# A change to a kernel

A Trainium2 kernel in Tile. Each change is traced through the code before it is run; then its result is given, and at the end why.

## The inputs

From the reference program:

~~~python
D_MODEL = 1024
BATCH = 1
SEQ = 1024
DEPTH = 2
DEC_BATCH = 1
DEC_SEQ = 64
PAST_LEN = 1024
CHUNK = 64
N_EVEN = (DEPTH + 1) // 2
N_ODD = DEPTH // 2
D_POOL = D_MODEL // 2
POOL_WINDOWS = (2, 4, 8, 16)
N_POOL_GROUPS = len(POOL_WINDOWS)
POOL_GROUP = D_POOL // N_POOL_GROUPS
POOL_STATE = max(POOL_WINDOWS) - 1
D_RNN = D_MODEL // 2
N_RNN_BLOCKS = 8
RNN_BLOCK = D_RNN // N_RNN_BLOCKS
CONV_WIDTH = 4
RG_C = 8.0
HEAD_DIM = 64
N_Q_HEADS = D_MODEL // HEAD_DIM
N_KV_HEADS = 4
GROUP = N_Q_HEADS // N_KV_HEADS
WINDOW = 128
N_MEM = 256
N_MEM_HEADS = 4
MEM_HEAD_DIM = D_MODEL // N_MEM_HEADS
D_FF = 4 * D_MODEL
EPS = 1e-6
NEG_INF = -1e30
kernel_name = 'hybrid_stream_pool_rglru_swa_step'
~~~

The reference program's inputs, by name, type and shape:

~~~text
x_prompt: float32 [1, 1024, 1024]
x_sample: float32 [1, 64, 1024]
state_pool: float32 [1, 1, 15, 512]
state_conv: float32 [1, 1, 3, 512]
state_lru: float32 [1, 1, 512]
cache_swa_k: float32 [1, 1, 128, 4, 64]
cache_swa_v: float32 [1, 1, 128, 4, 64]
cache_mem_k: float32 [2, 1, 256, 4, 256]
cache_mem_v: float32 [2, 1, 256, 4, 256]
mem_prompt: float32 [1, 256, 1024]
norm_mix: float32 [2, 1024]
norm_cross: float32 [2, 1024]
norm_mem: float32 [2, 1024]
norm_mlp: float32 [2, 1024]
norm_final: float32 [1024]
w_in_even: float32 [1, 1024, 1536]
conv_w: float32 [1, 4, 512]
conv_b: float32 [1, 512]
w_rg_a: float32 [1, 8, 64, 64]
b_rg_a: float32 [1, 512]
w_rg_x: float32 [1, 8, 64, 64]
b_rg_x: float32 [1, 512]
rg_lambda: float32 [1, 512]
pool_w: float32 [1, 4, 128, 128]
pool_scale: float32 [1, 512]
w_out_even: float32 [1, 1024, 1024]
w_qkv_odd: float32 [1, 1024, 1536]
attn_sinks: float32 [1, 16]
w_o_odd: float32 [1, 1024, 1024]
w_mq: float32 [2, 1024, 1024]
w_mk: float32 [2, 1024, 1024]
w_mv: float32 [2, 1024, 1024]
w_mo: float32 [2, 1024, 1024]
w_up: float32 [2, 1024, 4096]
w_down: float32 [2, 4096, 1024]
~~~

## The kernel

This version passes the check below. Parts that the changes do not touch are left out, as marked.

~~~python
from contextlib import ExitStack
import concourse.bass as bass
import concourse.tile as tile
from concourse import mybir
from concourse.masks import make_identity
F32 = mybir.dt.float32
F32R = mybir.dt.float32r
AF = mybir.ActivationFunctionType
OP = mybir.AluOpType
AX = mybir.AxisListType
D = 1024
KC = D // 128
NT1 = 512
NT2 = 576
T = NT1 + NT2
WIDTH = (NT1, NT2)
START = (0, NT1)
BLOCKS = (((0, 512),), ((0, 288), (288, 288)))
NFF = 32
EPS = 1e-6
NCOL = 9
G_MIX, G_CROSS, G_MEM, G_MLP, G_FIN = 0, 2, 4, 6, 8
V_CONVW, V_CONVB, V_BA, V_BX, V_LAM, V_PSC, V_SCONV, V_SLRU, V_SPOOL = 0, 4, 5, 6, 7, 8, 9, 12, 13
NV = 28
RW = (512, 580)
HALVES = [range(4), range(4, 8)]
U11, U21, U22, T1, T2, T3, T4, U12 = range(8)
S1, S2, S3, S4 = range(4)
SEVEN = [
# ... lines 30 to 37 left out
TH = T // 2
def body(ctx, tc, I, O):
    nc = tc.nc
    act, dve, pool, pe = nc.scalar, nc.vector, nc.gpsimd, nc.tensor
    PSUM = bass.MemoryType.PSUM
    def dram(t, offset, ap):
        return bass.AP(tensor=t.tensor, offset=t.offset + offset, ap=ap)
    def f32(ap):
        return ap.bitcast(F32)
    const = ctx.enter_context(tc.tile_pool(name="const", bufs=1))
    xpool = ctx.enter_context(tc.tile_pool(name="xp", bufs=1))
    wst = ctx.enter_context(tc.tile_pool(name="wst", bufs=3))
    wpp = ctx.enter_context(tc.tile_pool(name="wpp", bufs=3))
    hpp = ctx.enter_context(tc.tile_pool(name="hpp", bufs=8))
    nrm = ctx.enter_context(tc.tile_pool(name="nrm", bufs=1))
    scr = ctx.enter_context(tc.tile_pool(name="scr", bufs=1, space=bass.MemoryType.DRAM))
    ps_mm = ctx.enter_context(tc.tile_pool(name="ps_mm", bufs=2, space=PSUM))
    ps_s = ctx.enter_context(tc.tile_pool(name="ps_s", bufs=4, space=PSUM))
    ps_t = ctx.enter_context(tc.tile_pool(name="ps_t", bufs=2, space=PSUM))
    def bank(p, tag):
        return p.tile([128, 512], F32, tag=tag, name=tag)
    def mm_bank():
        return bank(ps_mm, "mm")
    def s_bank():
        return bank(ps_s, "s")
    def t_bank():
        return bank(ps_t, "t")
    def cols(w, c0, n, k0=0, nk=KC):
        ncols = w.shape[-1]
        return [(slice(0, 128), None, dram(w, k0 * 128 * ncols + c0, [[ncols, 128], [128 * ncols, nk], [1, n]]))]
    def q_cols(w, p, g):
        ncols = w.shape[-1]
        return [(slice(0, 128), h, dram(w, (8 * p + 4 * h + g) * 64, [[ncols, 128], [128 * ncols, KC], [1, 64]]))
                for h in range(2)]
    def o_rows(w, n):
        ncols = w.shape[-1]
        out = []
        for h in range(2):
            for p in range(2):
                src = dram(w, (8 * p + 4 * h) * 64 * ncols + n * 128, [[ncols, 64], [64 * ncols, 4], [1, 128]])
                out.append((slice(64 * h, 64 * h + 64), p, src))
        return out
# ... lines 80 to 86 left out
    def plan_dense(w, order, tag):
        for n in order:
            plan.append(((tag, n), "n", cols(w, n * 128, 128)))
    IN_ORDER = [4, 8, 0, 5, 9, 1, 6, 10, 2, 7, 3, 11]
    def plan_cross(l):
        for s in range(2):
            plan_dense(I["w_mq"][l], range(8), ("mq", l, s))
            plan_dense(I["w_mo"][l], range(8), ("mo", l, s))
# ... lines 95 to 99 left out
                def quarter(c, r):
                    return dram(w, (4 * g + r) * 128 * D + c * 512, [[D, 128], [256 * D, 2], [1, 512]])
# ... lines 102 to 117 left out
    sums = [[scr.tile([128, 2, 2, 512], F32, name=f"sums{l}_{g}") for g in range(8)] for l in range(2)]
# ... lines 119 to 133 left out
    class Weights:
        def __init__(self):
            self.loaded, self.split, self.used = 0, 0, 0
            self.stage, self.tiles = {}, {}
            self.staged, self.more = 0, None
            self.stop, self.room = stops[0], 3
            self.turn = 0
        def load(self):
            if self.loaded >= self.stop or self.staged >= self.room:
                return False
            key, kind, pieces = plan[self.loaded][:3]
            self.staged += 1
            st = wst.tile([128, 1024], F32, tag="st", name="st")
            for rows, part, src in pieces:
                if kind == "n":
                    dst = st.rearrange("p (k n) -> p k n", n=128)
                elif kind == "d":
                    dst = st.rearrange("p (k n) -> p k n", n=256)
                elif kind == "s":
                    dst = st.rearrange("p (k n) -> p k n", n=512)
                elif kind == "q":
                    dst = st.rearrange("p (k h n) -> p k h n", h=2, n=64)[:, :, part]
                else:
                    dst = st.rearrange("p (q k n) -> p q k n", q=2, n=128)[rows, part]
                nc.sync.dma_start(dst, src)
            if kind == "s":
                self.combine(st, *plan[self.loaded][3:])
            self.stage[self.loaded] = st
            self.loaded += 1
            return True
        def combine(self, st, more, keep):
            for op, src in more:
# ... lines 166 to 168 left out
                for i in range(2):
                    if tag == "sx":
                        t = self.more.tile([128, 512], F32, tag=f"sx{i}", name=f"sx{i}", bufs=1)
                    else:
                        t = nrm.tile([128, NT2], F32, tag=tag if tag == "rb" else ("ss", "sq")[i], name="sx",
# ... lines 174 to 185 left out
        def do_split(self):
            st = self.stage.pop(self.split)
            key, kind = plan[self.split][:2]
            if kind == "s" and key[3] < 5:
                wt = self.more.tile([128, 2, 1024], F32R, tag="wd", name="wd", bufs=5)
            else:
                wt = wpp.tile([128, 2, 1024], F32R, tag="wp", name="wp")
            act.activation(wt[:, 0], st, AF.Copy)
            dve.tensor_tensor(wt[:, 1], st, f32(wt[:, 0]), OP.subtract)
            self.tiles[self.split] = wt
            self.staged -= 1
            self.split += 1
        def ahead(self, n=2):
            while self.split < min(self.used + n, self.stop):
                while self.load():
                    pass
                if plan[self.split][1] == "s" and self.more is None:
                    return
                self.do_split()
            while self.load():
                pass
        def resume(self, l, room):
            self.stop, self.room = (stops + [len(plan)])[l + 1], room
        def get(self, key):
            assert plan[self.used][0] == key, (plan[self.used][0], key)
            if self.used not in self.tiles:
                self.ahead()
            wt = self.tiles.pop(self.used)
            self.used += 1
            n = {"d": 256, "s": 512}.get(plan[self.used - 1][1], 128)
            return wt.rearrange("p a (k n) -> p a k n", n=n)
    W = Weights()
    def product(ps, small, big, in_order=False):
        terms = small + big
        for i, (a, b) in enumerate(terms):
            m = pe.matmul(ps, a, b, start=i == 0, stop=i == len(terms) - 1)
            if in_order:
                tc.keep_in_program_order(m)
    def dense(ps, wt, c0, nk, rhs, order=None):
        terms = []
        for ks in order or [range(nk)]:
            small, big = [], []
            for k in ks:
                h, l = rhs(k)
                wh, wl = wt[:, 0, k, c0:c0 + 128], wt[:, 1, k, c0:c0 + 128]
                small += [(wl, h), (wh, l)]
                big.append((wh, h))
            terms += small + big
        product(ps, terms, [])
    def split(h, l, src, on_act=True):
        if on_act:
            act.activation(h, src, AF.Copy)
        else:
            dve.tensor_copy(h, src)
        dve.tensor_tensor(l, src, f32(h), OP.subtract)
    class Pair:
        def __init__(self, whole=True):
            self.h, self.l = [], []
            if whole:
                self.more()
                self.more()
        def more(self):
            self.h.append(hpp.tile([128, 4, NT2], F32R, tag="hp", name="hpH"))
            self.l.append(hpp.tile([128, 4, NT2], F32R, tag="hp", name="hpL"))
        def at(self, c, c0=0, n=None, rows=slice(0, 128)):
            n = NT2 - c0 if n is None else n
            return (self.h[c // 4][rows, c % 4, c0:c0 + n], self.l[c // 4][rows, c % 4, c0:c0 + n])
        def rhs(self, c0, n):
            return lambda k: self.at(k, c0, n)
    ident = const.tile([128, 128], F32, name="ident")
    make_identity(nc, ident)
    ones = const.tile([128, 1], F32, name="ones")
    dve.memset(ones, 1.0)
    mhalf = const.tile([128, 8], F32, name="mhalf")
    dve.memset(mhalf, -0.5)
    gcol = const.tile([128, KC, NCOL], F32, name="gcol")
    vcol = const.tile([128, 4, NV], F32, name="vcol")
    sink = const.tile([128, 2, 8], F32, name="sink")
    nsink = const.tile([128, 2, 8], F32, name="nsink")
    x = [[xpool.tile([128, WIDTH[s]], F32, name=f"x{s}_{c}") for c in range(KC)] for s in range(2)]
    class Norm:
        def __init__(self, s, g, pair=True, plain=False):
            self.s, self.g, self.plain = s, g, plain
            self.n = WIDTH[s]
            self.rc = self.rb = None
            self.count = 0
            self.pair = Pair() if pair and not plain else None
            self.out = None if pair else [hpp.tile([128, 4, NT2], F32, tag="hp", name="yT") for _ in range(2)]
            if pair or plain:
                self.ss = nrm.tile([128, NT2], F32, tag="ss", name="ss", bufs=1)
            else:
                self.ss = hpp.tile([128, 4, NT2], F32, tag="hp", name="ssT")[:, 0]
        def chunk(self, c):
            xc, n = x[self.s][c], self.n
            g = gcol[:, c, self.g:self.g + 1]
            if self.plain:
                pass
            elif self.pair is not None:
                h, l = self.pair.at(c, 0, n)
                act.activation(h, xc, AF.Copy, scale=g)
                dve.scalar_tensor_tensor(l, xc, g, f32(h), OP.mult, OP.subtract)
            else:
                act.activation(self.out[c // 4][:, c % 4, :n], xc, AF.Copy, scale=g)
            self.count += 1
            if self.count == 1:
                act.activation(self.ss[:, :n], xc, AF.Square)
            else:
                sq = nrm.tile([128, NT2], F32, tag="sq", name="sq", bufs=1)
                act.activation(sq[:, :n], xc, AF.Square)
                dve.tensor_tensor(self.ss[:, :n], self.ss[:, :n], sq[:, :n], OP.add)
        def columns(self, bank=t_bank):
            if self.rc is not None:
                return
            n = self.n
            nb = (n + 127) // 128
            ps = bank()
            for b in range(nb):
                m = min(128, n - 128 * b)
                pe.matmul(ps[:m, b:b + 1], self.ss[:, 128 * b:128 * b + m], ones, start=True, stop=True)
            self.rc = nrm.tile([128, 8], F32, tag="rc", name="rc", bufs=2)
            rc = self.rc
            for m, b0, b1 in ((128, 0, 4), (64, 4, nb)):
                if b1 > b0:
                    dve.tensor_scalar(rc[:m, b0:b1], ps[:m, b0:b1], 1.0 / D, EPS, op0=OP.mult, op1=OP.add)
                    pool.tensor_tensor(rc[:m, b0:b1], rc[:m, b0:b1], mhalf[:m, b0:b1], OP.pow)
        def rows(self, bank=t_bank):
            if self.rb is not None:
                return
            self.columns(bank)
            n = self.n
            self.rb = nrm.tile([128, NT2], F32, tag="rb", name="rb", bufs=2)
            ps = bank()
            for b in range(4):
                pe.transpose(ps[:, 128 * b:128 * b + 128], self.rc[:, b:b + 1].to_broadcast([128, 128]), ident)
            act.activation(self.rb[:, :512], ps, AF.Copy)
            if n > 512:
                ps = bank()
                pe.transpose(ps[:, :64], self.rc[:64, 4:5].to_broadcast([64, 128]), ident[:64, :64])
                act.activation(self.rb[:, 512:n], ps[:, :64], AF.Copy)
    def load_vectors(p):
        v1 = p.tile([NCOL, D], F32, name="v1")
        for i, nm in ((G_MEM, "norm_mem"), (G_MIX, "norm_mix"), (G_CROSS, "norm_cross"), (G_MLP, "norm_mlp")):
            pool.dma_start(v1[i:i + 2], I[nm])
        pool.dma_start(v1[G_FIN:G_FIN + 1], I["norm_final"][None, :])
        v2 = p.tile([NV, 512], F32, name="v2")
# ... lines 331 to 334 left out
        raw = p.tile([128, 16], F32, name="sinks")
# ... lines 336 to 341 left out
        ps = t_bank()
        for c in range(KC):
            pe.transpose(ps[:, c * NCOL:(c + 1) * NCOL], v1[:, c * 128:(c + 1) * 128], ident[:NCOL, :NCOL])
        dve.tensor_copy(gcol.rearrange("p a b -> p (a b)"), ps[:, :KC * NCOL])
        ps = t_bank()
        for c in range(4):
            pe.transpose(ps[:, c * NV:(c + 1) * NV], v2[:, c * 128:(c + 1) * 128], ident[:NV, :NV])
        dve.tensor_copy(vcol.rearrange("p a b -> p (a b)"), ps[:, :4 * NV])
    def load_x(s):
# ... lines 351 to 353 left out
        for b in range(4):
            if b % 2 == 0:
                t = hpp.tile([128, 4, NT2], F32, tag="hp", name="xn").rearrange("p a b -> p (a b)")
            nat.append(t[:, b % 2 * D:b % 2 * D + D])
            pool.dma_start(nat[b], xp[START[s] + 128 * b:START[s] + 128 * b + 128, :])
        if s:
            t = hpp.tile([128, 4, NT2], F32, tag="hp", name="xn").rearrange("p a b -> p (a b)")
            nat.append(t[:, :D])
            pool.dma_start(nat[4][:64], xs)
        yield
        for c in range(KC):
            ps = t_bank()
            for b in range(4):
                pe.transpose(ps[:, 128 * b:128 * b + 128], nat[b][:, c * 128:(c + 1) * 128], ident)
            act.activation(x[s][c][:, :512], ps, AF.Copy)
            if s:
                ps = s_bank()
                pe.transpose(ps[:, :64], nat[4][:64, c * 128:(c + 1) * 128], ident[:64, :64])
                dve.tensor_copy(x[s][c][:, 512:], ps[:, :64])
            yield
    kvd = {}
    def memory_load(p):
        mn = p.tile([128, 2, D], F32, name="memn")
        gm = p.tile([2, D], F32, name="memg")
        nc.sync.dma_start(gm, I["norm_mem"])
        nc.sync.dma_start(mn[:, 0], I["mem_prompt"][0, :128])
        W.load()
        nc.sync.dma_start(mn[:, 1], I["mem_prompt"][0, 128:])
        W.load()
        ps = t_bank()
        for c in range(KC):
            pe.transpose(ps[:, 2 * c:2 * c + 2], gm[:, c * 128:(c + 1) * 128], ident[:2, :2])
        gT = p.tile([128, KC, 2], F32, name="memgT")
        dve.tensor_copy(gT.rearrange("p a b -> p (a b)"), ps[:, :2 * KC])
        banks = [t_bank(), t_bank(), s_bank(), s_bank()]
        for b in range(2):
            for c in range(KC):
                at = 256 * (c % 2) + 128 * b
                pe.transpose(banks[c // 2][:, at:at + 128], mn[:, b, c * 128:(c + 1) * 128], ident)
        return mn, banks, gT
    def factors(p, mn):
        ms = p.tile([128, 2], F32, name="mems")
        junk = hpp.tile([128, 4, NT2], F32, tag="hp", name="junk").rearrange("p a b -> p (a b)")[:, :D]
        for b in range(2):
            act.activation(junk, mn[:, b], AF.Square, accum_out=ms[:, b:b + 1])
        dve.tensor_scalar(ms, ms, 1.0 / D, EPS, op0=OP.mult, op1=OP.add)
        pool.tensor_tensor(ms, ms, mhalf[:, :2], OP.pow)
        rb = p.tile([128, 256], F32, name="memrb")
        ps = mm_bank()
        for b in range(2):
            pe.transpose(ps[:, 128 * b:128 * b + 128], ms[:, b:b + 1].to_broadcast([128, 128]), ident)
        act.activation(rb, ps[:, :256], AF.Copy)
        return ms, rb
    def memory_kv(p, mn, banks, gT):
        mT = p.tile([128, KC, 256], F32, name="memT")
        for l in range(2):
            mh = p.tile([128, KC, 256], F32R, tag="mh", name="mh", bufs=1)
            ml = p.tile([128, KC, 256], F32R, tag="ml", name="ml", bufs=1)
            for c in range(KC):
                g = gT[:, c, l:l + 1]
                src = mT[:, c] if l else banks[c // 2][:, 256 * (c % 2):256 * (c % 2) + 256]
                act.activation(mh[:, c], src, AF.Copy, scale=g)
                dve.scalar_tensor_tensor(ml[:, c], src, g, f32(mh[:, c]), OP.mult, OP.subtract)
                if l == 0 and c % 2:
                    dve.tensor_copy(mT[:, c - 1:c + 1].rearrange("p a b -> p (a b)"), banks[c // 2])
            if l == 0:
                ms, rb = factors(p, mn)
            for j in range(4):
                kT = p.tile([128, 2, 256], F32, tag="kT", name="kT", bufs=2)
                nat = p.tile([128, 2, 256], F32, tag="mnat", name="mnat", bufs=3)
                for c in range(2):
                    wt = W.get(("mk", l, 2 * j + c))
                    ps = mm_bank()
                    dense(ps[:, :256], wt, 0, KC, lambda k: (mh[:, k], ml[:, k]))
                    dve.tensor_tensor(kT[:, c], ps[:, :256], rb, OP.mult)
                    W.ahead()
                pt = t_bank()
                for m in range(2):
                    for c in range(2):
                        pe.transpose(pt[:, (2 * m + c) * 128:(2 * m + c + 1) * 128], kT[:, c, m * 128:(m + 1) * 128],
                                     ident)
                act.activation(nat.rearrange("p a b -> p (a b)"), pt, AF.Copy)
                pool.dma_start(O["mem_k_p"][l, 0, :, j, :].rearrange("(m p) d -> p m d", p=128), nat)
                kvd[l, 0, j] = scr.tile([128, 2, 256], F32, name=f"kT{l}_{j}")
                pool.dma_start(kvd[l, 0, j], kT)
                nat = p.tile([128, 2, 256], F32, tag="mnat", name="mnat", bufs=3)
                pv = [s_bank(), s_bank()]
                for i in range(2):
                    wt = W.get(("mv", l, j, i))
                    for b in range(2):
                        for k in range(4):
                            h, lo = (t[:, 4 * i + k, b * 128:b * 128 + 128] for t in (mh, ml))
                            terms = ((lo, wt[:, 0, k]), (h, wt[:, 1, k]), (h, wt[:, 0, k]))
                            for t, (x_, w_) in enumerate(terms):
                                pe.matmul(pv[b][:, :256], x_, w_, start=i + k + t == 0, stop=i + k + t == 6)
                    W.ahead()
                for b in range(2):
                    act.activation(nat[:, b], pv[b][:, :256], AF.Copy, scale=ms[:, b:b + 1])
                pool.dma_start(O["mem_v_p"][l, 0, :, j, :].rearrange("(m p) d -> p m d", p=128), nat)
                kvd[l, 1, j] = scr.tile([128, 2, 256], F32, name=f"v{l}_{j}")
                pool.dma_start(kvd[l, 1, j], nat)
                yield
    class Mixer:
        def __init__(self, p, queue):
            self.p, self.queue, self.owner = p, queue, {}
            self.y, self.jobs, self.open = [None, None], [[], []], [True, False]
            pwH = p.tile([128, 4, 128], F32R, name="pwH")
            pwL = p.tile([128, 4, 128], F32R, name="pwL")
            st = hpp.tile([128, 4, NT2], F32, tag="hp", name="gst")[:, :, :128]
# ... lines 463 to 466 left out
            for gi, nm in enumerate(("w_rg_a", "w_rg_x")):
                gH = p.tile([128, 4, 128], F32R, name=f"gwH{gi}")
                gL = p.tile([128, 4, 128], F32R, name=f"gwL{gi}")
                st = hpp.tile([128, 4, NT2], F32, tag="hp", name="gst")[:, :, :128]
# ... lines 471 to 476 left out
            self.inv = p.tile([128, 16], F32, name="inv")
            pool.iota(self.inv, pattern=[[1, 16]], base=1, channel_multiplier=0, allow_small_or_imprecise_dtypes=True)
            self.invc = p.tile([128, 4, 16], F32, name="invc")
# ... lines 480 to 483 left out
            self.tail_x = p.tile([128, 4, 3], F32, name="tail_x")
            self.tail_p = p.tile([128, 4, 15], F32, name="tail_p")
            self.tail_h = p.tile([128, 4], F32, name="tail_h")
            self.state = p.tile([128, 2, 4, 19], F32, name="state")
        def decay(self):
            p = self.p
            lam = vcol[:, :, V_LAM]
            t = p.tile([128, 8, 4], F32, name="dec")
# ... lines 492 to 494 left out
            dve.tensor_scalar(pos, pos, 0.0, None, op0=OP.max)
            act.activation(e, ab, AF.Exp, scale=-1.0)
            dve.tensor_scalar(z, e, 2.0, None, op0=OP.add)
            dve.reciprocal(z, z)
# ... lines 499 to 506 left out
            self.c8 = p.tile([128, 2, 4], F32, name="c8")
            dve.tensor_scalar(self.c8[:, 0], s, -8.0, None, op0=OP.mult)
            dve.tensor_scalar(self.c8[:, 1], s, 8.0, None, op0=OP.mult)
        def pieces(self, s):
            return ((0, 512, 0),) if s == 0 else ((0, 512, 0), (512, 64, 1))
        def scaled(self, dst, pad, s, b, ps, rb):
            b0, bn = b
            for o, n, q in self.pieces(s):
                lo, hi = max(o, b0), min(o + n, b0 + bn)
                if lo < hi:
                    at = lo + pad * (q + 1)
                    dve.tensor_tensor(dst[:, at:at + hi - lo], ps[:, lo - b0:hi - b0], rb[:, lo:hi], OP.mult)
        def tile_of(self, tag, width, job):
            old = self.owner.setdefault(tag, [])
            while len(old) >= 2 and not old[-2].done:
                self.queue.step()
            old.append(job)
            return self.p.tile([128, width], F32, tag=tag, name=tag, bufs=2)
        def project(self, s, norm):
            rb = None
            for idx, n in enumerate(IN_ORDER):
# ... lines 528 to 558 left out
        def out_pair(self, s):
            if self.y[s] is None:
                self.y[s] = Pair()
            return self.y[s]
        def gap(self, s, t, pad):
            return [(t[:, o + pad * q:o + pad * q + n], o, n) for o, n, q in self.pieces(s)]
        def rnn_chunk(self, s, c, U, job):
# ... lines 566 to 576 left out
            xc = p.tile([128, 580], F32, tag="xc", name="xc", bufs=1)
# ... lines 578 to 584 left out
            xh = p.tile([128, 580], F32R, tag="xh", name="xh", bufs=1)
            xl = p.tile([128, 580], F32R, tag="xl", name="xl", bufs=1)
# ... lines 587 to 590 left out
            for gi, nm in enumerate("ri"):
                g = p.tile([128, 580], F32, tag="gate" + nm, name="gate" + nm, bufs=1)
# ... lines 593 to 600 left out
            a = p.tile([128, 580], F32, tag="a", name="a", bufs=1)
            t = p.tile([128, 580], F32, tag="t", name="t", bufs=1)
# ... lines 603 to 611 left out
            h = p.tile([128, 580], F32, tag="h", name="h", bufs=1)
# ... lines 613 to 624 left out
            G = job.gate
# ... lines 626 to 635 left out
        def pool_chunk(self, s, g, U):
            p = self.p
            if s == 0:
                L = 527
                dve.memset(U[:, 0:15], 0.0)
                dve.tensor_copy(self.tail_p[:, g], U[:, 512:527])
            else:
                L = 606
# ... lines 644 to 648 left out
            for k in range(g + 1):
                nxt = p.tile([128, 606], F32, tag=f"A{k % 2}", name=f"A{k % 2}", bufs=1)
# ... lines 651 to 656 left out
            d = p.tile([128, NT2], F32, tag="d", name="d", bufs=1)
# ... lines 658 to 666 left out
            dh = p.tile([128, 580], F32R, tag="xh", name="dh", bufs=1)
            dl = p.tile([128, 580], F32R, tag="xl", name="dl", bufs=1)
# ... lines 669 to 683 left out
        def states(self):
            p = self.p
            for q, suffix in ((0, "p"), (1, "s")):
                ps = t_bank()
                for c in range(4):
                    pe.transpose(ps[:19, c * 128:(c + 1) * 128], self.state[:, q, c], ident)
                o = p.tile([19, 512], F32, tag="so", name="so", bufs=1)
                act.activation(o, ps[:19], AF.Copy)
                pool.dma_start(O["pool_" + suffix][0, 0], o[0:15])
                pool.dma_start(O["conv_" + suffix][0, 0], o[15:18])
                pool.dma_start(O["lru_" + suffix][0], o[18:19])
# ... lines 695 to 697 left out
        def __init__(self):
            self.jobs = []
        def add(self, job):
            self.jobs.append(job)
        def step(self, n=1):
            for _ in range(n):
                for job in list(self.jobs):
                    said = next(job.gen, "end")
                    if said == "end":
                        job.done = True
                        self.jobs.remove(job)
                    if said is None:
                        break
        def drain(self):
            while self.jobs:
                self.step()
# ... lines 714 to 726 left out
    def cross(l, s, norm, p, then):
# ... lines 728 to 730 left out
        def load_kv(j, which, q):
            if j < 4 and q <= s:
                tag = "kv"[which] + str(q)
                t = p.tile([128, 2, 2, 256], F32R, tag=tag, name=tag, bufs=2 - q)
                st = p.tile([128, 2, 256], F32, tag="kvst", name="kvst", bufs=2)
# ... lines 736 to 750 left out
        def query(j):
            qh = p.tile([128, 2, NT2], F32R, tag="qh", name="qh", bufs=1)
            ql = p.tile([128, 2, NT2], F32R, tag="ql", name="ql", bufs=1)
            for c in range(2):
# ... lines 755 to 763 left out
                for b0, bn, ps in pss:
                    q32 = p.tile([128, 512], F32, tag="q32", name="q32", bufs=1)
# ... lines 766 to 774 left out
        def scores(j):
            qh, ql = st["q", j]
            ps_of = []
            for q, bl in groups:
# ... lines 779 to 789 left out
                mx = p.tile([128, 2], F32, tag="mx", name="mx", bufs=3)
                sm = p.tile([128, 2], F32, tag="sm", name="sm", bufs=3)
                pr = p.tile([128, 2, 256], F32, tag="pr", name="pr", bufs=3)
# ... lines 793 to 800 left out
        def flip(j):
            prs = st.pop(("p", j))
            t = p.tile([128, 2, 2, NT2], F32R, tag="tp", name="tp", bufs=1)
# ... lines 804 to 814 left out
        def values(j):
# ... lines 816 to 831 left out
            if s:
# ... lines 833 to 843 left out
                o32 = p.tile([128, 2, 2, 64], F32, tag="o32", name="o32", bufs=1)
# ... lines 845 to 868 left out
    def fetch_u(us, p, m, g):
        ur = p.tile([128, 2, TH], F32, tag="ur", name="ur", bufs=3)
        nc.sync.dma_start(ur, us[g][:, SEVEN[m][1]])
        return ur
    def load_u(us, p, m, g, ur=None):
        ur = fetch_u(us, p, m, g) if ur is None else ur
        t = hpp.tile([128, 4, NT2], F32R, tag="hp", name="uhl").rearrange("p a b -> p (a b)")
        h, lo = (t[:, 2 * TH * i:2 * TH * i + 2 * TH] for i in range(2))
        split(h, lo, ur.rearrange("p a b -> p (a b)"))
        return t[:, :4 * TH].rearrange("p (i k t) -> p i k t", i=2, k=2)
    def gains(s, g, raw, c):
        h = WIDTH[s] // 2
        for t in range(2):
            act.activation(raw[f"B{c // 4 + 1}{t + 1}"][:, c % 4], x[s][c][:, t * h:t * h + h], AF.Copy,
                           scale=gcol[:, c, g:g + 1])
    def operands(s, g, nm, raw, ops, alloc):
        h = WIDTH[s] // 2
        def scaled(dst, k0, t):
            if alloc is not None:
                factor = nm.rb[:, t * h:t * h + h].unsqueeze(1).to_broadcast([128, 4, h])
                dve.tensor_tensor(dst, dst, factor, OP.mult)
                return
            for c in range(4):
                dve.scalar_tensor_tensor(dst[:, c], x[s][k0 + c][:, t * h:t * h + h], gcol[:, k0 + c, g:g + 1],
                                         nm.rb[:, t * h:t * h + h], OP.mult, OP.mult)
        def parts(b):
            if b not in ops:
                ops[b] = alloc(b)
            split(ops[b][:, 0], ops[b][:, 1], raw[b])
# ... lines 898 to 925 left out
    WT = dict(zip((1, 2, 3, 4, 5, 6, 7), ("A11", "A12", "S4", "A22", "S1", "S2", "S3")))
    BT = dict(zip((1, 2, 3, 4, 5, 6, 7), ("B11", "B21", "B22", "T4", "T1", "T2", "T3")))
    STREAM = ["A22", "A11", "S2", "S1", "A12", "S3", "S4"]
    class Up:
# ... lines 930 to 953 left out
        def load(self, k, odd):
            if k < len(self.streams):
                st = wst.tile([128, 1024], F32, tag="st", name="st")
                w, n = I["w_up"][self.l], 2 * self.streams[k] + odd
                nc.sync.dma_start(st.rearrange("p (k n) -> p k n", n=128), cols(w, n * 128, 128)[0][2])
                self.st[k, odd] = st
        def weights(self, w):
# ... lines 961 to 966 left out
            if len(self.wp) == j:
                if j % 2 == 0:
                    self.pair = wpp.tile([128, 2, 1024], F32R, tag="wp", name="wp") if j < 6 else self.one
# ... lines 970 to 988 left out
        def first(self, n):
            if n == 5:
                self.load(0, 1)
                self.load(0, 0)
                self.load(1, 1)
            if n >= 5:
                for i in [i for i in sorted(self.at) if i <= 0]:
                    while self.at[i] and (self.at[i][0] // 2 <= n - 5 or n == 7):
                        self.weights(self.at[i].pop(0))
        def run(self, ops, bufs, us, hook):
            banks, cs, done = {}, {}, set()
            def add(to, a, b, op=OP.add):
                dve.tensor_tensor(to, b, a, op)
# ... lines 1002 to 1010 left out
            def finish(r):
# ... lines 1012 to 1014 left out
                if not sums_of_u:
                    sums_of_u.extend(nrm.tile([128, NT2], F32, tag=tag, name=tag, bufs=1) for tag in ("ss", "sq"))
# ... lines 1017 to 1056 left out
    def mlp(l, back, nm, last):
        g = G_MLP + l
        up = Up(l)
        us = [scr.tile([128, 7, 2, TH], F32, name=f"u{l}_{i}") for i in range(8)]
        def wide(name, dtype=F32):
            return hpp.tile([128, 4, NT2], dtype, tag="hp", name=name).rearrange("p a b -> p (a b)")
        def raws(s):
            h = WIDTH[s] // 2
            pairs = [t[:, :8 * h].rearrange("p (i c t) -> p i c t", i=2, c=4) for t in map(wide, ("rc", "ra", "rb"))]
            raw = {b: pairs[i // 2][:, i % 2] for i, b in enumerate(("T1", "T2", "B11", "B12", "B22", "B21"))}
            raw["T4"] = raw["B11"]
            return raw
        def operand(b):
            return wide(b, F32R).rearrange("p (i k t) -> p i k t", i=2, k=4)
        with phase(f"mlp{l}") as outer:
            up.one = outer.tile([128, 2, 512], F32R, name="wp7")
            one = outer.tile([128, 1152], F32, name="uC2")
            held = ExitStack()
            p = held.enter_context(phase(f"up{l}"))
            ops = [{b: p.tile([128, 2, 4, 256], F32R, name=f"{b}_{l}") for b in BT.values()}, {}]
# ... lines 1077 to 1080 left out
            def then(n):
                for _ in range(3):
                    next(make, None)
                if n == 5:
                    assert next(make, None) is None
                    raw1.update(raws(1))
                    for c in range(5):
                        gains(1, g, raw1, c)
                if n >= 5:
                    gains(1, g, raw1, n)
                up.first(n)
# ... lines 1092 to 1173 left out
    class Window:
        def __init__(self, p):
            self.p = p
            self.k = [[p.tile([128, 128 + NT2], F32R, name=f"k{i}_{a}") for i in range(2)] for a in range(2)]
            self.vz = [p.tile([128, 2, 2, 192], F32R, name=f"vz{b}") for b in range(7)]
            for t in self.vz:
                dve.memset(f32(t[:, :, :, 64:128]), 0.0)
            self.bd = [p.tile([128, 2, 128], F32R, name=f"bd{b}") for b in range(3)]
            for t in self.bd:
                dve.memset(f32(t), 0.0)
            self.ck = [p.tile([128, 2, 128], F32R, name=f"ck{a}") for a in range(2)]
        def block(self, b):
            return self.vz[b % 5 if b < 8 else 5 + b // 10]
        def put(self, b, src, rows=slice(0, 128), which=slice(0, 2)):
            at = slice(0, 3, 2) if which == slice(0, 2) else slice(2 * which.start, 2 * which.start + 1)
            h, l = (self.block(b)[rows, part].rearrange("p i (a d) -> p i a d", d=64)[:, :, at] for part in range(2))
            split(h, l, src[rows, :, which])
        def caches(self):
# ... lines 1192 to 1195 left out
            kn = p.tile([128, 256], F32, tag="nat", name="nat", bufs=1)
            pool.dma_start(kn, ck.rearrange("m k d -> m (k d)"))
            vm = cv.rearrange("m k d -> m (k d)")
            vn = p.tile([128, 256], F32, tag="nat", name="nat", bufs=1)
# ... lines 1200 to 1202 left out
            vn = p.tile([128, 256], F32, tag="nat", name="nat", bufs=1)
# ... lines 1204 to 1212 left out
        def project(self, s, norm):
# ... lines 1214 to 1222 left out
            for i in range(4):
# ... lines 1224 to 1233 left out
                wide = p.tile([128, 64 + NT2], F32, tag="r", name="kv32", bufs=2)
# ... lines 1235 to 1272 left out
            for pg in range(8):
                wt = W.get((("q", s), pg))
                for b0, bn in (((0, 512),), ((0, 320), (320, 256)))[s]:
                    ps = mm_bank()
                    dense(ps[:, :bn], wt, 0, KC, norm.pair.rhs(b0, bn))
                    q32 = p.tile([128, 512], F32, tag="q32", name="q32", bufs=1)
# ... lines 1279 to 1287 left out
        def store(self, ps, nm):
            p = self.p
            nat = p.tile([128, 256], F32, tag="nat", name="nat", bufs=1)
            act.activation(nat, ps[:, :256], AF.Copy)
            pool.dma_start(O[nm + "_p"][0, 0].rearrange("m k d -> m (k d)"), nat)
            nat = p.tile([128, 256], F32, tag="nat", name="nat", bufs=1)
            act.activation(nat[:64], ps[:64, 256:512], AF.Copy)
            pool.dma_start(O[nm + "_s"][0, 0, 64:128].rearrange("m k d -> m (k d)"), nat[:64])
        def queries(self, tiles, i):
            return tiles[i].rearrange("p a b -> p (a b)").rearrange("p (n g t) -> p n g t", g=4, t=64)
        def turns(self, n):
            return (0, 1) if n % 2 == 0 else (1, 0)
        def valid(self, n):
            return ((128, 192), (0, 64)) if n == 0 else ((64, 192), (64, 192)) if n == 1 else ((0, 192), (0, 192))
        def value_blocks(self, n):
            if n == 16:
                return 9, 10, 10, 9
            if n == 0:
                return None, None, 0, 0
            return n // 2 - 1 + n % 2, n // 2, n // 2 + n % 2, n // 2 - 1 if n > 1 else None
# ... lines 1308 to 1322 left out
        def maxima(self, j):
            n, i, p = j["n"], j["i"], self.p
            mx, es = (p.tile([128, 4], F32, tag=nm, name=nm, bufs=3) for nm in ("mx", "es"))
            cs = slice(4 * i, 4 * i + 4)
            for f, (lo, hi) in enumerate(self.valid(n)):
                dve.tensor_reduce(mx[:, 2 * f:2 * f + 2], j["s"][f][:, :, lo:hi], axis=AX.X, op=OP.max, negate=True)
            dve.tensor_tensor(mx, mx, nsink[:, n % 2, cs], OP.min)
            dve.tensor_tensor(es, mx, sink[:, n % 2, cs], OP.add)
            j["mx"], j["es"] = mx, es
        def exponentials(self, j):
            n, p = j["n"], self.p
            pr = p.tile([128, 2, 384], F32, tag="pr", name="pr", bufs=2)
            sm = p.tile([128, 4], F32, tag="sm", name="sm", bufs=3)
            for f, (lo, hi) in enumerate(self.valid(n)):
                if n == 1:
                    act.activation(pr[:, :, 192 * f:192 * f + 64], j["s"][f][:, :, lo:lo + 64], AF.Copy, scale=0.0)
                for gp in range(2):
                    c = 2 * f + gp
# ... lines 1341 to 1344 left out
        def factors(self, j):
            if "factors" in j:
                return
            j["factors"] = True
            dve.tensor_tensor(j["sm"], j["sm"], j["es"], OP.add)
            dve.reciprocal(j["sm"], j["sm"])
        def normalise(self, j):
            if "normal" in j:
                return
            j["normal"] = True
            for f, (lo, hi) in enumerate(self.valid(j["n"])):
                part = j["pr"][:, :, 192 * f + lo:192 * f + hi]
                by = j["sm"][:, 2 * f:2 * f + 2].unsqueeze(2).to_broadcast([128, 2, hi - lo])
                pool.tensor_tensor(part, part, by, OP.mult)
        def flip(self, j):
            n, pr = j["n"], j["pr"]
            if n:
                j["big"] = t_bank()
                for f in range(2):
                    for gp in range(2):
                        c0 = 256 * f + 128 * gp
                        pe.transpose(j["big"][:, c0:c0 + 128], pr[:, gp, 256 * f:256 * f + 128], ident)
            j["small"] = mm_bank()
            for gp in range(2):
                pe.transpose(j["small"][:, 128 * gp:128 * gp + 128], pr[:, gp, 128:256], ident)
        def spread(self, j):
            n, i = j["n"], j["i"]
            t = hpp.tile([128, 4, NT2], F32R, tag="hp", name="probs").rearrange("p a b -> p (a b)")
            th, tl = t[:, :768], t[:, 768:1536]
            j["th"], j["tl"] = th, tl
            act.activation(th[:, 512:768], j["small"][:, :256], AF.Copy)
            if n:
                act.activation(th[:, :512], j["big"], AF.Copy)
            blocks = self.value_blocks(n)
            for f, a in enumerate(self.turns(n)):
                if blocks[2 + f] is not None:
                    rows = slice(64 * f, 64 * f + 64)
                    src = self.block(blocks[2 + f])[rows, :, i, 128 * a:128 * a + 64]
                    dst = self.bd[2 if n == 16 else n % 2][rows, :, 64 * a:64 * a + 64]
                    if f:
                        dve.tensor_copy(dst, src)
                    else:
                        act.activation(dst, src, AF.Copy)
        def rest(self, j):
            dve.tensor_tensor(j["tl"][:, 512:768], j["small"][:, :256], f32(j["th"][:, 512:768]), OP.subtract)
            if j["n"]:
                dve.tensor_tensor(j["tl"][:, :512], j["big"], f32(j["th"][:, :512]), OP.subtract)
        def values(self, j):
# ... lines 1393 to 1395 left out
            def add(vh, vl, ts):
                few.extend([(vl, th[:, ts]), (vh, tl[:, ts])])
                most.append((vh, th[:, ts]))
            bd = self.bd[2 if n == 16 else n % 2]
            add(bd[:, 0], bd[:, 1], slice(512, 768))
            for f, a in enumerate(self.turns(n)):
                if n:
                    v, cs = self.block(blocks[f]), slice(64 * a, 64 * a + 128)
                    add(v[:, 0, i, cs], v[:, 1, i, cs], slice(256 * f, 256 * f + 256))
            j["o"] = mm_bank()
            product(j["o"][:, :256], few, most)
        def result(self, j, part):
            n, i = j["n"], j["i"]
            c0 = 64 * (n - 8 * (n >= 8))
            if len(self.o.h) <= i:
                self.o.more()
            h, l = (t[i][:, :, c0:c0 + 64] for t in (self.o.h, self.o.l))
            src = j["o"][:, :256].rearrange("p (g t) -> p g t", g=4)
            if part == 0:
                act.activation(h, src, AF.Copy)
            else:
                dve.tensor_tensor(l, src, f32(h), OP.subtract)
        def start(self, s):
            chunks = [4, 5, 6, 7, 0, 1, 2, 3] if s == 0 else list(range(8, 17))
            self.jobs = [dict(n=n, i=i) for i in range(2) for n in chunks]
            self.o = Pair(False)
        def step(self, t):
            def at(k):
                return [self.jobs[t - k]] if 0 <= t - k < len(self.jobs) else []
# ... lines 1425 to 1446 left out
        def attend(self):
            with tc.manual_schedule():
                for t in range(2, len(self.jobs) + 3):
                    self.step(t)
    def prepared(s, g, plain=False):
        norm = Norm(s, g, plain=plain)
        for c in range(KC):
            norm.chunk(c)
        norm.rows()
        return norm
    def phase(name):
        return tc.tile_pool(name=name, bufs=1, reuse_waits="tile")
    def store_y(norm, bank):
        s = norm.s
        norm.columns(bank)
        nb = 4 + s
        ys = []
        for b in range(nb):
            if b % 2 == 0:
                t = hpp.tile([128, 4, NT2], F32, tag="hp", name="ysb").rearrange("p a b -> p (a b)")
            ys.append(t[:, b % 2 * D:b % 2 * D + D])
        for h in range(2):
            for b in range(nb):
                m = 128 if b < 4 else 64
                y = ys[b]
                pt = s_bank()
                for c in range(4):
                    pe.transpose(pt[:m, c * 128:(c + 1) * 128], norm.out[h][:, c, b * 128:b * 128 + m], ident)
                if (b + h) % 2 == 0:
                    act.activation(y[:m, 512 * h:512 * h + 512], pt[:m], AF.Copy, scale=norm.rc[:m, b:b + 1])
                else:
                    dve.tensor_scalar(y[:m, 512 * h:512 * h + 512], pt[:m], norm.rc[:m, b:b + 1], None, op0=OP.mult)
                dst = O["y_sample"][0] if b == 4 else O["y_prompt"][0, START[s] + 128 * b:START[s] + 128 * b + 128]
                nc.sync.dma_start(dst[:, 512 * h:512 * h + 512], y[:m, 512 * h:512 * h + 512])
    def main():
        with phase("memory") as p:
            mem = memory_load(p)
# ... lines 1484 to 1491 left out
            assert not todo
        norm = prepared(0, G_MIX)
        with phase("mixer") as p:
            q = Queue()
            mx = Mixer(p, q)
            first = mx.project(0, norm)
            for _ in IN_ORDER[1:]:
                next(first)
                q.step(5)
            next(first)
            norm = prepared(1, G_MIX)
            q.step(5)
            second = mx.project(1, norm)
            for _ in range(3):
                next(second)
# ... lines 1507 to 1517 left out
        for l in range(2):
            if l == 1:
                with phase("window") as p:
                    win = Window(p)
                    win.caches()
                    win.project(0, norms[0])
                    win.attend()
                    norm = prepared(1, G_MIX + 1)
                    project_back(0, ("wo", 0), win.o, order=HALVES, spare=4)
                    win.project(1, norm)
                    win.attend()
                    c1 = prepared(0, G_CROSS + 1)
                    project_back(1, ("wo", 1), win.o, order=HALVES, spare=2)
            with phase(f"cross{l}") as p:
# ... lines 1532 to 1534 left out
                back = cross(l, 1, nexts[0], p, lambda: nexts.append(prepared(0, G_MLP + l, True)))
            norms = [None, None]
            def last(s):
                if s > l:
                    while True:
                        yield
                norms[s] = Norm(s, G_FIN, pair=False) if l else Norm(s, G_MIX + 1)
                for c in range(4, 8):
                    norms[s].chunk(c)
                for c in range(4):
                    yield
                    norms[s].chunk(c)
                if l:
                    store_y(norms[s], s_bank)
                else:
                    norms[s].rows(s_bank)
            mlp(l, back, nexts[1], last)
    main()
_INS = ['x_prompt', 'x_sample', 'state_pool', 'state_conv', 'state_lru', 'cache_swa_k', 'cache_swa_v', 'cache_mem_k',
        'cache_mem_v', 'mem_prompt', 'norm_mix', 'norm_cross', 'norm_mem', 'norm_mlp', 'norm_final', 'w_in_even',
        'conv_w', 'conv_b', 'w_rg_a', 'b_rg_a', 'w_rg_x', 'b_rg_x', 'rg_lambda', 'pool_w', 'pool_scale', 'w_out_even',
        'w_qkv_odd', 'attn_sinks', 'w_o_odd', 'w_mq', 'w_mk', 'w_mv', 'w_mo', 'w_up', 'w_down']
_OUTS = [('y_prompt', (1, 1024, 1024)), ('y_sample', (1, 64, 1024)), ('pool_p', (1, 1, 15, 512)),
# ... lines 1558 to 1561 left out
def kernel(**inputs):
# ... lines 1563 to 1567 left out
    for name in _INS:
        a = _np.ascontiguousarray(inputs[name])
        arrays[f"in_{name}_dram"] = a
        ins[name] = nc.dram_tensor(f"in_{name}_dram", a.shape, mybir.dt.from_np(a.dtype), kind="ExternalInput").ap()
    for name, shape in _OUTS:
        outs[name] = nc.dram_tensor(f"out_{name}_dram", shape, F32, kind="ExternalOutput").ap()
# ... lines 1574 to 1578 left out
~~~

## The check

Each version is built for the chip and then run in the instruction-level simulator with its race detector on. The run must end, and the outputs must be finite and agree with the reference within bounds. A version can fail by a data race, a semaphore race, a deadlock, NaN or inf, wrong values, a read of memory that it has not written, or a refusal by the build. The simulator fills memory that was never written with NaN and refuses most reads of bytes that still belong to an earlier tile. Tile gives a tile its slot at its first write; tiles of one tag take their slots in the order in which the code first writes them, while other ready work may be reordered; a deadlock over slots is found when the kernel is built.

## Change 1, to the kernel above

~~~diff
--- before.py
+++ after.py
@@ -375,16 +375,16 @@
     def memory_load(p):
         mn = p.tile([128, 2, D], F32, name="memn")
         gm = p.tile([2, D], F32, name="memg")
-        nc.sync.dma_start(gm, I["norm_mem"])
+        act.dma_start(gm, I["norm_mem"])
         nc.sync.dma_start(mn[:, 0], I["mem_prompt"][0, :128])
+        nc.sync.dma_start(mn[:, 1], I["mem_prompt"][0, 128:])
         W.load()
-        nc.sync.dma_start(mn[:, 1], I["mem_prompt"][0, 128:])
         W.load()
         ps = t_bank()
         for c in range(KC):
             pe.transpose(ps[:, 2 * c:2 * c + 2], gm[:, c * 128:(c + 1) * 128], ident[:2, :2])
         gT = p.tile([128, KC, 2], F32, name="memgT")
-        dve.tensor_copy(gT.rearrange("p a b -> p (a b)"), ps[:, :2 * KC])
+        act.activation(gT.rearrange("p a b -> p (a b)"), ps[:, :2 * KC], AF.Copy)
         banks = [t_bank(), t_bank(), s_bank(), s_bank()]
         for b in range(2):
             for c in range(KC):
@@ -1458,26 +1458,34 @@
         return tc.tile_pool(name=name, bufs=1, reuse_waits="tile")
     def store_y(norm, bank):
         s = norm.s
-        norm.columns(bank)
         nb = 4 + s
         ys = []
         for b in range(nb):
             if b % 2 == 0:
                 t = hpp.tile([128, 4, NT2], F32, tag="hp", name="ysb").rearrange("p a b -> p (a b)")
             ys.append(t[:, b % 2 * D:b % 2 * D + D])
-        for h in range(2):
-            for b in range(nb):
-                m = 128 if b < 4 else 64
-                y = ys[b]
-                pt = s_bank()
-                for c in range(4):
-                    pe.transpose(pt[:m, c * 128:(c + 1) * 128], norm.out[h][:, c, b * 128:b * 128 + m], ident)
-                if (b + h) % 2 == 0:
-                    act.activation(y[:m, 512 * h:512 * h + 512], pt[:m], AF.Copy, scale=norm.rc[:m, b:b + 1])
-                else:
-                    dve.tensor_scalar(y[:m, 512 * h:512 * h + 512], pt[:m], norm.rc[:m, b:b + 1], None, op0=OP.mult)
-                dst = O["y_sample"][0] if b == 4 else O["y_prompt"][0, START[s] + 128 * b:START[s] + 128 * b + 128]
-                nc.sync.dma_start(dst[:, 512 * h:512 * h + 512], y[:m, 512 * h:512 * h + 512])
+        def rows(h, b):
+            return 128 if b < 4 else 64
+        def turn(h, b):
+            m = rows(h, b)
+            pt = s_bank()
+            for c in range(4):
+                pe.transpose(pt[:m, c * 128:(c + 1) * 128], norm.out[h][:, c, b * 128:b * 128 + m], ident)
+            return pt
+        def out(h, b, pt):
+            m, y = rows(h, b), ys[b]
+            if (b + h) % 2 == 0:
+                act.activation(y[:m, 512 * h:512 * h + 512], pt[:m], AF.Copy, scale=norm.rc[:m, b:b + 1])
+            else:
+                dve.tensor_scalar(y[:m, 512 * h:512 * h + 512], pt[:m], norm.rc[:m, b:b + 1], None, op0=OP.mult)
+            dst = O["y_sample"][0] if b == 4 else O["y_prompt"][0, START[s] + 128 * b:START[s] + 128 * b + 128]
+            nc.sync.dma_start(dst[:, 512 * h:512 * h + 512], y[:m, 512 * h:512 * h + 512])
+        ahead = [(1, b, turn(1, b)) for b in range(4)]
+        norm.columns(bank)
+        for h, b, pt in ahead:
+            out(h, b, pt)
+        for h, b in [(1, b) for b in range(4, nb)] + [(0, b) for b in range(nb)]:
+            out(h, b, turn(h, b))
     def main():
         with phase("memory") as p:
             mem = memory_load(p)
@@ -1545,7 +1553,7 @@
                     yield
                     norms[s].chunk(c)
                 if l:
-                    store_y(norms[s], s_bank)
+                    store_y(norms[s], mm_bank if s else s_bank)
                 else:
                     norms[s].rows(s_bank)
             mlp(l, back, nexts[1], last)
~~~

### Trace

1. The hunks, in the diff's order.
 - `memory_load`, first DMA: `gm` is loaded from the ScalarE queue instead of SP.
 - `memory_load`, second half of `mn`: its DMA moves ahead of the first `W.load()`; same queue, same bytes.
 - `memory_load`, `gT`: the copy out of a `t` bank moves from VectorE to ScalarE. Shape [128, 16] fp32.
 - `store_y`: `norm.columns(bank)` moves from the top to after four turned banks `(1, 0)` to `(1, 3)`, tag `s`. The rest runs as `out(h, b, turn(h, b))`, half 1 before half 0. `ys` is still taken from `hpp`.
 - `last`: the bank function handed to `store_y` becomes `mm_bank if s else s_bank`.

2. `act.dma_start(gm, I["norm_mem"])`. The destination is SBUF, the source DRAM, both fp32, with no cast. The Trainium skill's DMA page names SP and ACT as the two engines whose DMAs use the hardware descriptor generator, so a plain load is legal here. The reader is `pe.transpose(..., gm[:, ...], ident[:2, :2])` on another engine. Tile tracks the access to `gm` and places the wait whichever queue issues it. This closes.

3. Does moving the second `mn` load change who waits for what? It writes `mn[:, 1]`, 4096 bytes per partition, disjoint from `mn[:, 0]`. The two `W.load()` calls still run one after the other, so `staged` goes up by the same amount under the same `room` of 3, and the plan index advances as before. The transposes of `mn[:, b]` come later and depend on both loads. Only the timing moves.

4. `act.activation(gT..., ps[:, :2 * KC], AF.Copy)`. ScalarE may read PSUM, and the output is fp32 in SBUF. `ps[:, :16]` is fully written by eight transposes of 2 columns each over 128 partitions (in_ is [2, 128]). Its readers are `g = gT[:, c, l:l + 1]`, used as `scale` on ScalarE and as a scalar on VectorE. A same-engine read after write needs a semaphore, and Tile tracks the dependency. After `ps`, `banks` takes two more `t` banks with `bufs=2`; the second of these waits for the first `ps` to be released, and that release needs only the copy, which itself needs only `gm`. No cycle.

5. Now `store_y` when `l == 1` and `s == 0`. `last(0)` does not enter the endless loop, since `0 > 1` is false. It builds `Norm(0, G_FIN, pair=False)`, runs `chunk` for 4 to 7 and then 0 to 3, and calls `store_y(norms[0], mm_bank if s else s_bank)`. With `s` = 0 the conditional gives `s_bank`.
 `nb` = 4, so `ys` has four views in two `hpp` tiles.

6. The list `ahead`, by hand. The pool is `ps_s = ... bufs=4` and the tag is `"s"`.
 - b = 0: `pt` is s-tile A, first written by its first transpose, from `norm.out[1][:, 0, 0:128]`. Slot 1 of 4.
 - b = 1: s-tile B, slot 2.
 - b = 2: s-tile C, slot 3.
 - b = 3: s-tile D, slot 4.
 All four are stored in the list and none has been read. The slots may be different physical banks depending on earlier users, but there are only four of them.

7. `norm.columns(bank)` comes next. Is `self.rc` already set, so that it returns at once? `Norm.__init__` sets `self.rc = self.rb = None`, and `chunk` does not touch it. On the `l` = 1 path `rows` is not called; the branch is `if l: store_y(...)`. So the body runs, and `ps = bank()` is s-tile E. Its first write is `pe.matmul(ps[:m, b:b + 1], self.ss[...], ones, ...)`. Tiles of one tag are first written in code order, so E comes after A, B, C and D and needs one of them released.

8. When is A released? Its accessors are four transposes and the reader in `out(1, 0, ptA)`. There `(b + h) % 2` = 1, so the reader is `dve.tensor_scalar(y..., pt[:m], norm.rc[:m, 0:1], ...)`. B is read by `act.activation(..., scale=norm.rc[:m, 1:2])`, C by VectorE with `rc[:, 2:3]`, and D by ScalarE with `rc[:, 3:4]`. Each of the four readers takes `norm.rc`.

9. Who writes `norm.rc`? Only `dve.tensor_scalar(rc[:m, b0:b1], ps[:m, b0:b1], ...)` and then the `pow` on GpSimd, both inside `columns`. The first reads E. The chain is therefore: the matmul into E waits for a release among A to D; that release waits for an `out` reader; the reader waits for `rc`; `rc` waits for E. The cycle is closed.

10. Can reordering open it? Placing E before D would break the per-tag order. Moving the `out` readers earlier does not help, because their `rc` operand is true data. Earlier holders of tag `s` can only reduce the free slots. Could `bank` be some other pool at this call? `columns(self, bank=t_bank)` uses its argument, `store_y` passes its own `bank` through, and `s_bank` is `bank(ps_s, "s")`. The old order took E first, with `out` following each single `pt`, so the cycle is new.

11. Is the `s` = 0 call certain? `mlp(l, back, nexts[1], last)` has its body left out. `last` is shared by both layers, and `norms[0]` is consumed by `win.project(0, norms[0])` after layer 0, so `last(0)` is used there. In layer 1, `store_y` with `START[0]` is the only printed writer of rows 0 to 511 of `y_prompt`.

12. The `s` = 1 call, for completeness. `bank` is `mm_bank`, so `columns` takes a slot of tag `mm` while the four `s` banks are held. This escapes the cycle of step 9, provided the unprinted users of `mm` release theirs. Then b = 4 of half 1 and all of half 0 take `s` banks singly, each consumed at once by `out`. For b = 4, `m` = 64 and the transpose writes `pt[:64, ...]`, the rows that are read. `rc[:64, 4:5]` is written by the `(64, 4, nb)` entry.

13. `ys` order. Each `ysb` tile is first written as b rises in half 1, then again in half 0 at other columns; this agrees with the order of the `tile()` calls. The output DMAs cover disjoint 512-column halves. Nothing is found here.

14. Weighing. The memory hunks and the `s` = 1 call close. The `s` = 0 call needs five live banks of a four-slot tag, with the fifth feeding the release of the other four. It depends on no timing, and the slot search at build time should meet it before any data is computed. The forecast is a deadlock over the slots of tag `s`.

Verdict before the run: it deadlocks (chance of passing: 3 in 100).

### Result

The version deadlocked.

~~~text
DeadlockException: Deadlock detected!
Tile s_28588 (needed by I-28589, InstMatmult from kernel.py::304) is waiting for a slot of tag 's' (without tag= or offset=, a tile's tag is its name) of pool 'ps_s' (bufs=4); all of that tag's slots are held by s_28568, s_28573, s_28578, s_28583.
Tile sq_28642 (needed by I-28643, InstActivation from kernel.py::294) is waiting for a slot of tag 'sq' (without tag= or offset=, a tile's tag is its name) of pool 'nrm' (bufs=1); all of that tag's slots are held by sq_28638.
If the tiles on a line above must be live at the same time, raise bufs= for their tag or give some of them another tag.
  line 1582, in kernel: with tile.TileContext(nc) as tc, ExitStack() as ctx:
~~~

## Trying a fix

Steps 6 to 9 found it: s_28588 is tile E; s_28568 to s_28583 are A to D, filling `bufs=4`. The sq_28642 line likely follows from it. A repair must leave E one `s` slot; three turns ahead do so without relying on unprinted `mm` users.

~~~diff
--- before.py
+++ after.py
@@ -1481,9 +1481,9 @@
             dst = O["y_sample"][0] if b == 4 else O["y_prompt"][0, START[s] + 128 * b:START[s] + 128 * b + 128]
             nc.sync.dma_start(dst[:, 512 * h:512 * h + 512], y[:m, 512 * h:512 * h + 512])
-        ahead = [(1, b, turn(1, b)) for b in range(4)]
+        ahead = [(1, b, turn(1, b)) for b in range(3 + s)]
         norm.columns(bank)
         for h, b, pt in ahead:
             out(h, b, pt)
-        for h, b in [(1, b) for b in range(4, nb)] + [(0, b) for b in range(nb)]:
+        for h, b in [(1, b) for b in range(len(ahead), nb)] + [(0, b) for b in range(nb)]:
             out(h, b, turn(h, b))
     def main():
~~~

For `s` = 0, three turned banks plus E make four, and the message shows that all four slots were obtainable there. E's matmuls then yield `rc`, and the readers release the rest. `range(len(ahead), nb)` picks up `(1, 3)`, so no block is lost. The remaining risk is the `s` = 1 call, hidden until now: four `s` banks plus one `mm` slot, against holders in left-out lines. A pass is likely. Chance of passing: 85 in 100.

The patched version passed the check.

The run confirms that three turned banks plus E fit tag `s`, and that the `s` = 1 call, with four turned banks and an `mm` bank, builds and gives values within bounds; the patched version was not run on a chip.

The patch cures the fault and gives up one early turn for `s` = 0. "A repair must leave E one `s` slot" is too strong: another tag for E also breaks the cycle.

## Why change 1 failed

The rules that decide are that a tile's slot is freed only after its last access and that tiles of one tag are first written in code order; the second is stated with the check.

Before the change, `store_y` called `norm.columns(bank)` first, so in code order `rc` was written before any bank was turned, and each `pt` was read straight after it was filled. One free slot at a time was enough.

On a chip. The build stops while the instructions are being ordered, so no program exists and nothing reaches a chip.

The trace in hindsight. The forecast was right, and step 9 decided it. Steps 6 to 8 count four held and a fifth wanted, as the message does.

Step 4 is false where it says the copy "itself needs only `gm`": the transposes before it also read `ident[:2, :2]`. The finding there stands, since `ident` is made earlier.

The result settles step 11's question whether the `s` = 0 call is reached, which had rested on the left-out body of `mlp`. Step 12 rests on unprinted users of `mm`; the patched version keeps that call and passes, which supports it. The blocked `sq` tile was not foreseen.

To carry over. When a change fills several tiles of one tag ahead of their readers, count them together with any tile of that tag taken before the first reader can run, compare the count with `bufs`, and check whether that reader needs a value computed from the later tile.
